# A change to a kernel

A Trainium2 kernel in raw Bass. Each change is traced through the code before it is run; then its result is given, and at the end why.

## The inputs

From the reference program:

~~~python
D_MODEL = 1024
BATCH = 1
SEQ = 128
DEPTH = 1
DEC_BATCH = 1
DEC_SEQ = 1024
PAST_LEN = 256
GRID_W = 64
MIX_WIDTH = D_MODEL
POOL_WIDTH = MIX_WIDTH // 4
POOL_WINDOWS = (2, 4, 8, 16)
N_POOL_GROUPS = len(POOL_WINDOWS)
POOL_GROUP = POOL_WIDTH // N_POOL_GROUPS
NA_WIDTH = MIX_WIDTH // 2
NA_HEAD_DIM = 64
NA_HEADS = NA_WIDTH // NA_HEAD_DIM
NA_ROWS = 8
NA_COLS = 16
Q_BLOCK = 128
DN_WIDTH = MIX_WIDTH - POOL_WIDTH - NA_WIDTH
DN_HEAD_DIM = 64
DN_HEADS = DN_WIDTH // DN_HEAD_DIM
DN_CONV = 4
DN_CHUNK = 64
N_EXPERTS = 16
N_EXPERT_GROUPS = 4
EXPERTS_PER_GROUP = N_EXPERTS // N_EXPERT_GROUPS
TOP_K = 2
D_EXPERT = 512
IN_SIZES = (POOL_WIDTH, NA_WIDTH, NA_WIDTH, NA_WIDTH, 3 * DN_WIDTH, DN_WIDTH, 2 * DN_HEADS, 2 * DN_HEADS)
IN_WIDTH = sum(IN_SIZES)
EPS = 1e-6
F32 = jnp.float32
kernel_name = 'hybrid_pool_natten_deltanet_moe_diffusion_step'
~~~

The reference program's inputs, by name, type and shape:

~~~text
x_prompt: float32 [1, 128, 1024]
x_sample: float32 [1, 1024, 1024]
cache_na_k: float32 [1, 1, 8, 256, 64]
cache_na_v: float32 [1, 1, 8, 256, 64]
state_dn: float32 [1, 1, 2, 4, 64, 64]
c: float32 [1, 1024]
c_ctx: float32 [1024]
norm1_g: float32 [1, 1024]
norm2_g: float32 [1, 1024]
w_ada: float32 [1, 1024, 6144]
b_ada: float32 [1, 6144]
w_in: float32 [1, 1024, 2832]
w_out: float32 [1, 1024, 1024]
w_pool: float32 [1, 4, 64, 64]
pool_scale: float32 [1, 256]
q_norm_g: float32 [1, 64]
k_norm_g: float32 [1, 64]
rpb: float32 [1, 8, 15, 31]
dn_conv_w: float32 [1, 4, 768]
dn_a_log: float32 [1, 2, 4]
dn_dt_bias: float32 [1, 2, 4]
dn_norm_g: float32 [1, 64]
w_router: float32 [1024, 16]
b_router: float32 [16]
w_gate: float32 [1, 16, 1024, 512]
w_up: float32 [1, 16, 1024, 512]
w_down: float32 [1, 16, 512, 1024]
~~~

## The kernel

This version passes the check below. Parts that the changes do not touch are left out, as marked.

~~~python
import concourse.bass as bass
from concourse import mybir
F32 = mybir.dt.float32
U32 = mybir.dt.uint32
F32R = mybir.dt.float32r
ALU = mybir.AluOpType
ACT = mybir.ActivationFunctionType
AX = mybir.AxisListType
P = 128
D = 1024
KD = D // P
CTX, LAT = 128, 1024
N_TOK = CTX + LAT
NT = N_TOK // P
POOL_W, NA_W, DN_W = 256, 512, 256
HEAD = 64
# ... lines 17 to 30 left out
POOL_ROW = POOL_LAT + LAT + POOL_PAD
CONV_CTX = 1
CONV_LAT = CONV_CTX + CTX + 2 + 1
# ... lines 34 to 39 stand in the diff
SLOTS = N_EXP * CAP + OVER * P
COL_POOL = 0
COL_Q = COL_POOL + POOL_W
# ... lines 43 to 57 left out
THIRD = N_TOK // 3
# ... lines 59 to 73 left out
def load_projection(sp, s, d, g):
    col, width = GROUPS[g][:2]
    src = d["w_in"][0].rearrange("(k p) n -> p k n", p=P)[:, :, col:col + width]
# ... lines 77 to 79 left out
def views(nc, s):
# ... lines 81 to 83 left out
    def view(at, *shape):
        n = 1
        for x in shape:
            n *= x
        assert at + n <= s.WORDS, (at, n)
        v = arena[:, at:at + n]
        if len(shape) == 2:
            v = v.rearrange("p (a b) -> p a b", a=shape[0])
        elif len(shape) == 3:
            v = v.rearrange("p (a b c) -> p a b c", a=shape[0], b=shape[1])
        return v
    def parts(name, at, *shape, dtype=F32R):
        n = 1
        for x in shape:
            n *= x
        v = nc.alloc_sbuf_tensor_at(name, [P, n], dtype, offset=base + 4 * at)[:, :]
        return v.rearrange("p (a b) -> p a b", a=shape[0]) if len(shape) == 2 else v
    s.view = view
# ... lines 102 to 104 left out
    s.ident, s.tri_f, s.tri_b, s.block = cst("ident"), cst("tri_f"), cst("tri_b"), cst("block")
# ... lines 106 to 108 left out
    s.colmask, s.before, s.ones = cst("colmask"), cst("before"), cst("ones")
    s.grid16, s.token, s.count, s.spare = cst("grid16"), cst("token"), cst("count"), cst("spare")
    at = CST_W
# ... lines 112 to 115 left out
    s.ss = view(at, NT); at += NT
    s.rstd = view(at, NT); at += NT
# ... lines 118 to 132 left out
    s.hT_whole = [parts(f"hT_whole{i}", 43992 + 3072 * i, KD, THIRD, dtype=F32) for i in range(3)]
    s.hT_low = [parts(f"hT_low{i}", 43992 + 3072 * i, KD, THIRD) for i in range(3)]
# ... lines 135 to 140 left out
    s.w_whole, s.w_low, s.w_high = [], [], []
    for g, (_, width, _, _, x_at, high_at) in enumerate(GROUPS):
        s.w_whole.append(parts(f"w_whole{g}", x_at, KD, width, dtype=F32))
        s.w_low.append(parts(f"w_low{g}", x_at, KD, width))
        s.w_high.append(parts(f"w_high{g}", high_at, KD, width))
    s.x_all = view(21604, NT, D)
    s.qT = view(37876, 4, N_TOK)
    s.kT = view(42484, 4, N_TOK)
# ... lines 149 to 158 left out
    s.late_part = [view(42500 + 512 * i, 512) for i in range(2)]
# ... lines 160 to 165 left out
    s.o_naT = view(3072, 4, N_TOK)
    s.o_dn = view(7680, NT, DN_W)
    s.k_half, s.v_half = view(21640, NT, DN_W), view(23944, NT, DN_W)
    at = 26248
# ... lines 170 to 183 left out
    at = 37876
# ... lines 185 to 194 left out
    assert at + 1792 <= 52000
    s.pool_a, s.pool_b = view(19288, POOL_ROW), view(20464, POOL_ROW)
    s.pool_rc = [view(9984, POOL_ROW), view(52000, POOL_ROW)]
# ... lines 198 to 214 stand in the diff
    s.b_router = view(at, N_EXP); at += 16
    s.slot_idx = view(at, SLOTS // P).bitcast(U32); at += SLOTS // P
    s.slot_w, s.slot_w_ctx = [view(at + SLOTS // P * i, SLOTS // P) for i in range(2)]; at += 2 * (SLOTS // P)
    s.over_table = view(at, OVER + 1).bitcast(U32); at += OVER + 1
    assert at <= 52736
    at = 27648
# ... lines 221 to 247 left out
    s.unit_low = [parts(f"unit_low{i}", 3072 + 2048 * i, 2048) for i in range(UNIT_X)]
    s.unit_high = [parts(f"unit_high{i}", 17408 + 2048 * i, 2048) for i in range(UNIT_H)]
    s.hg_rows = view(49960, 2, D)
    s.hgT_high = [parts(f"hgT_high{i}", at, KD, CAP) for i, at in enumerate((31744, 45864))]
    s.hgT_low = [parts(f"hgT_low{i}", at, KD, CAP) for i, at in enumerate((33792, 47912))]
    s.hid_high = parts("hid_high", 35840, 4, CAP)
    s.hid_low = parts("hid_low", 36864, 4, CAP)
    s.hid_whole = [view(38400 + 256 * i, CAP) for i in range(2)]
    s.y_rows = [view(38912 + 1024 * i, D) for i in range(3)]
# ... lines 257 to 262 left out
def stage_front(nc, s, d):
    sem = s.sem
# ... lines 265 to 270 left out
    xn_ready, turned, n_act, n_dve, n_high, n_low = [sem("n1_" + n) for n in ("ready", "turned", "act_out", "dve_out", "high", "low")]
    product, act_out, dve_out, padded, v_stored = sem("proj_product"), sem("proj_act_out"), sem("proj_dve_out"), sem("proj_padded"), s.out_sem["v_stored"]
    high_done, low_done, low_pool = sem("w_high"), sem("w_low"), sem("w_low_pool")
    w0_in, w0_high = [sem(f"w0_in{h}") for h in range(2)], sem("w0_high")
    HALF = [slice(h * KD // 2, (h + 1) * KD // 2) for h in range(2)]
# ... lines 276 to 283 left out
    for g, (_, width, kind, first, _, _) in enumerate(GROUPS):
# ... lines 285 to 309 left out
        g, wc, (t0, n), _ = units[i]
# ... lines 311 to 314 left out
    with nc.Block() as block:
        @block.sync
        def _(sp):
# ... lines 318 to 320 left out
            for t in range(NT):
# ... lines 322 to 326 left out
                sp.dma_start(s.x_all[:, t, :], src).then_inc(s.x_in[t], 16)
# ... lines 328 to 330 left out
            for g in range(2, len(GROUPS)):
                if FREE_AFTER[g] is not None:
                    sp.wait_ge(product, last_of[FREE_AFTER[g]] + 1)
# ... lines 334 to 343 left out
        def _(pool):
            pool.wait_ge(w0_high, 2)
            nc.gpsimd.tensor_tensor(s.w_low[0][:, HALF[1]], s.w_whole[0][:, HALF[1]], s.w_high[0][:, HALF[1]].bitcast(F32),
                                    ALU.subtract).then_inc(low_pool, 1)
            pool.wait_ge(mod_turned, NB)
            for at, n in ((0, 1), (CONV_CTX + CTX, 3), (CONV_LAT + LAT, 2)):
                nc.gpsimd.memset(s.qkv_fm[:, :, at:at + n], 0.0).then_inc(padded, 1)
            pool.wait_ge(high_done, 1)
            nc.gpsimd.tensor_tensor(s.w_low[1], s.w_whole[1], s.w_high[1].bitcast(F32), ALU.subtract).then_inc(low_pool, 1)
            pool.wait_ge(product, LAST_V + 1)
            for at, n in ((0, POOL_PAD), (POOL_CTX + CTX, POOL_PAD), (POOL_LAT + LAT, POOL_PAD)):
                nc.gpsimd.memset(s.pool_fm[:, :, at:at + n], 0.0)
        @block.scalar
        def _(act):
            def split(g):
                act.wait_ge(s.w_loaded[g], 16)
                if HIGH_AFTER[g] is not None:
                    act.wait_ge(product, last_of[HIGH_AFTER[g]] + 1)
                nc.scalar.copy(s.w_high[g], s.w_whole[g]).then_inc(high_done, 1)
            def evict(i):
                act.wait_ge(product, i + 1)
# ... lines 365 to 367 left out
            def square(t):
                act.wait_ge(s.x_in[t], 16)
                if t >= 1:
                    act.wait_ge(squared[0], count_squares(t)[0])
                nc.scalar.activation(s.junk1, s.x_all[:, t, :], ACT.Square, accum_out=s.ss[:, t:t + 1]).then_inc(squared[0], 1)
            def deviate(t):
                who = 1 if t in SQUARES_DVE else 0
                act.wait_ge(squared[who], count_squares(t)[who] + 1)
                nc.scalar.activation(s.rstd[:, t:t + 1], s.ss[:, t:t + 1], ACT.Sqrt, bias=s.epsc, scale=1.0 / D).then_inc(std_done, 1)
# ... lines 377 to 399 left out
            for h in range(2):
                act.wait_ge(w0_in[h], 16)
                nc.scalar.copy(s.w_high[0][:, HALF[h]], s.w_whole[0][:, HALF[h]]).then_inc(w0_high, 1)
            for t in range(NT):
# ... lines 404 to 415 left out
                nc.scalar.copy(tile_of_third(s.hT_high, t), tile_of_third(s.hT_whole, t)).then_inc(n_high, 1)
# ... lines 417 to 437 left out
        def _(dve):
            def split(g):
                dve.wait_ge(high_done, g)
                nc.vector.tensor_tensor(s.w_low[g], s.w_whole[g], s.w_high[g].bitcast(F32), ALU.subtract).then_inc(low_done, 1)
            def evict(i):
                dve.wait_ge(product, i + 1)
# ... lines 444 to 446 left out
            def square(t):
                dve.wait_ge(s.x_in[t], 16)
                if count_squares(t)[1] >= 1:
                    dve.wait_ge(squared[1], count_squares(t)[1])
                nc.vector.scalar_tensor_tensor(s.junk1_dve, s.x_all[:, t, :], 1.0, s.x_all[:, t, :], ALU.mult, ALU.mult,
                                               accum_out=s.ss[:, t:t + 1]).then_inc(squared[1], 1)
            def scale_rows(t):
                dve.wait_ge(std_done, t + 1)
                nc.vector.reciprocal(s.rstd[:, t:t + 1], s.rstd[:, t:t + 1]).then_inc(rstd_done, 1)
# ... lines 456 to 479 left out
            nc.vector.tensor_tensor(s.w_low[0][:, HALF[0]], s.w_whole[0][:, HALF[0]], s.w_high[0][:, HALF[0]].bitcast(F32),
                                    ALU.subtract).then_inc(low_done, 1)
            dve.wait_ge(mod_done, 3)
            for t in range(NT):
# ... lines 484 to 492 left out
                nc.vector.tensor_tensor(tile_of_third(s.hT_low, t), tile_of_third(s.hT_whole, t),
                                        tile_of_third(s.hT_high, t).bitcast(F32), ALU.subtract).then_inc(n_low, 1)
# ... lines 495 to 594 left out
    sem = s.sem
# ... lines 596 to 603 left out
        def _(sp):
            for i in range(2):
                rows = slice(i * P, (i + 1) * P)
                sp.dma_start(s.kc_tm[:, i, :].rearrange("p (h d) -> p h d", h=NA_H),
                             d["cache_na_k"][0, 0, :, rows, :].rearrange("h p d -> p h d")).then_inc(cache_in, 16)
                sp.dma_start(s.vc_tm[:, i, :].rearrange("p (h d) -> p h d", h=NA_H),
                             d["cache_na_v"][0, 0, :, rows, :].rearrange("h p d -> p h d")).then_inc(cache_in, 16)
            sp.dma_start(s.kgain_row, d["k_norm_g"].to_broadcast([P, HEAD])).then_inc(gain_in, 16)
            sp.wait_ge(kn_done, 1)
            sp.dma_start(d["out_k"][0, 0].rearrange("h p d -> p h d"),
                         s.kn_ctx.rearrange("p (h d) -> p h d", h=NA_H)).then_inc(kn_stored, 16)
            sp.wait_ge(kn_stored, 16)
        @block.scalar
        def _(act):
            for j, (t, w) in enumerate(tiles):
                if j >= 2:
                    act.wait_ge(summed, j - 1)
                nc.scalar.activation(s.sq_ring[j % 2], tm[w][:, t, :], ACT.Square).then_inc(squared, 1)
            act.wait_ge(summed, len(tiles))
            nc.scalar.activation(s.qk_r, s.qk_ss, ACT.Sqrt, bias=s.epsc, scale=1.0 / HEAD).then_inc(std_done, 1)
            for i in range(2):
                act.wait_ge(kc_turned, i + 1)
                nc.scalar.copy(s.kcT[:, :, i * P:(i + 1) * P], s.bank[4 + i].rearrange("p (a b) -> p a b", a=4)).then_inc(kc_out, 1)
            for j, (t, w) in enumerate(tiles):
                act.wait_ge(turned, j + 1)
                dst = (s.qT, s.kT)[w][:, :, t * P:(t + 1) * P]
                nc.scalar.activation(dst, s.bank[j % 4].rearrange("p (a b) -> p a b", a=4), ACT.Copy,
                                     scale=(s.qgain, s.kgain)[w]).then_inc(out, 1)
# ... lines 632 to 650 left out
        def _(pe):
            pe.wait_ge(cache_in, 64)
            for i in range(2):
                for hp in range(4):
                    tr = nc.tensor.transpose(s.bank[4 + i][:, hp * P:(hp + 1) * P], s.kc_tm[:, i, hp * P:(hp + 1) * P], s.ident)
                tr.then_inc(kc_turned, 1)
            for j, (t, w) in enumerate(tiles):
                pe.wait_ge(scaled, j + 1)
                if j >= 4:
                    pe.wait_ge(out, j - 3)
                for hp in range(4):
                    tr = nc.tensor.transpose(s.bank[j % 4][:, hp * P:(hp + 1) * P], tm[w][:, t, hp * P:(hp + 1) * P], s.ident)
                tr.then_inc(turned, 1)
# ... lines 664 to 672 left out
def stage_attention(nc, s, d):
    sem = s.sem
# ... lines 675 to 691 left out
        t, r0, n, _ = tiles[q]
# ... lines 693 to 703 left out
        at = 2 * (j % 4) + par
        return v[:, at:at + 1]
    with nc.Block() as block:
        @block.sync
        def _(sp):
            sp.wait_ge(s.rpb_stored, 16)
            for h in range(NA_H):
                if h == 4:
                    load_late(sp, s, d, 0)
                if h >= 4:
                    sp.wait_ge(neg_max, NA_H + 2 * (Q - 1) * (h // 2 - 1))
                    sp.wait_ge(bias_ready, h - 3)
                for a in range(2):
                    src = bass.AP(tensor=d["rpb_rows"].tensor, offset=(h * 15 + 1 - a) * RPB_ROW + 15,
                                  ap=[[RPB_W - 1, GRID], [RPB_ROW, 14], [1, GRID]])
                    sp.dma_start(s.bias[h % 4][a * GRID:(a + 1) * GRID], src).then_inc(bias_in[h % 4], 16)
# ... lines 720 to 737 left out
        def _(act):
# ... lines 739 to 742 left out
            def weigh(j, par):
                act.wait_ge(neg_max, 2 * j + par + 1)
                w = weights(j, par)[:, 0:width(pairs[j][1])]
                nc.scalar.activation(w, w, ACT.Exp, scale=-1.0, bias=column(s.at_nm, j, par),
                                     accum_out=column(s.at_sum, j, par)).then_inc(weighted, 1)
# ... lines 748 to 756 left out
        def _(dve):
# ... lines 758 to 774 left out
            def biased_max(j, par):
# ... lines 776 to 788 left out
                else:
# ... lines 790 to 796 left out
                    nc.vector.tensor_scalar(w[:, 0:PAST], scores(par)[:, 0:PAST], 1.0, m1, ALU.mult, ALU.min,
                                            accum_out=nm).then_inc(neg_max, 1)
# ... lines 799 to 822 left out
        def _(pe):
# ... lines 824 to 855 left out
            def mix(j):
# ... lines 857 to 885 left out
def stage_dn_prepare(nc, s, d):
# ... lines 887 to 889 left out
    sem = s.sem
# ... lines 891 to 899 left out
    half = (slice(0, HEAD), slice(HEAD, P))
    FILLS = [(u, min(2, NT - 2 * u)) for u in range((NT + 1) // 2)]
    with nc.Block() as block:
# ... lines 903 to 986 left out
        def _(act):
            def late_part(i):
                act.wait_ge(rows_done, i + 1)
                if i >= 2:
                    act.wait_ge(rows_summed, i - 1)
                nc.scalar.copy(s.late_part[i % 2], s.bank[6 + i % 2]).then_inc(part_out, 1)
# ... lines 993 to 1107 left out
def stage_dn_scan(nc, s, d):
    sem = s.sem
# ... lines 1110 to 1115 left out
    dec_done, decT_done, eb_done, x_out, w_out = [both(n) for n in ("dec_done", "decT_done", "eb_done", "x_out", "w_out")]
# ... lines 1117 to 1120 left out
    half = (slice(0, HEAD), slice(HEAD, P))
# ... lines 1122 to 1160 left out
    with nc.Block() as block:
        @block.sync
        def _(sp):
            for r in range(2):
                for par, rows in enumerate(half):
                    sp.dma_start(s.state[3][rows, r * P:(r + 1) * P].rearrange("k (p v) -> k p v", p=2),
                                 d["state_dn"][0, 0, r].rearrange("(p par) k v -> par k p v", par=2)[par]).then_inc(state_in, 16)
            for c in range(2):
                sp.dma_start(s.pool_rc[c], d["pool_counts"][:, c]).then_inc(counts_in, 16)
            sp.wait_ge(s_ready, 2)
            for r in range(2):
                for par, rows in enumerate(half):
                    sp.dma_start(d["out_state"][0, 0, r].rearrange("(p par) k v -> par k p v", par=2)[par],
                                 s.state[2][rows, r * P:(r + 1) * P].rearrange("k (p v) -> k p v", p=2)).then_inc(state_out, 16)
            sp.wait_ge(state_out, 64)
# ... lines 1176 to 1307 left out
        def _(dve):
# ... lines 1309 to 1331 left out
            def first_z(n):
# ... lines 1333 to 1337 left out
                nc.vector.tensor_tensor(z, s.ident64.unsqueeze(1).to_broadcast([P, 8, HEAD]), z, ALU.subtract).then_inc(z_ready[n % 2], 1)
# ... lines 1339 to 1345 left out
            def next_z(n, m):
# ... lines 1347 to 1351 left out
                nc.vector.tensor_tensor(x.Z if m < LEVELS else kept(n).Z, x.Z, b, ALU.subtract).then_inc(z_ready[n % 2], 1)
# ... lines 1353 to 1426 left out
        def _(pe):
            BLOCKS = [(p, c) for p in range(2) for c in range(2)]
            def spread_g(n):
                m = turns(n)
                pe.wait_ge(stepped[n % 2], m + 1)
                if m >= 1:
                    pe.wait_ge(w_out[n % 2], m)
# ... lines 1434 to 1488 left out
            def make_w(n):
# ... lines 1490 to 1492 left out
                for k in range(8):
                    cols = slice(HEAD * k, HEAD * k + HEAD)
# ... lines 1495 to 1497 left out
            def make_v(i):
                n, b = i // 2, s.bank[6]
                if i % 2 == 0:
                    pe.wait_ge(w_out[n % 2], turns(n) + 1)
# ... lines 1502 to 1508 left out
                for r in range(2):
                    for p in range(2):
                        k = block_of(n, r, p, chunk(i, r))
                        cols, to = slice(HEAD * k, HEAD * k + HEAD), slice(HEAD * (2 * r + p), HEAD * (2 * r + p) + HEAD)
# ... lines 1513 to 1527 left out
            def make_o(i):
# ... lines 1529 to 1536 left out
                for r in range(2):
                    for p in range(2):
                        k, at = block_of(n, r, p, chunk(i, r)), HEAD * (2 * r + p)
                        cols = slice(HEAD * k, HEAD * k + HEAD)
                        for rows in half:
                            nc.tensor.matmul(b[rows, cols], kept(n).qd[rows, cols], state_read(i)[rows, at:at + HEAD], start=True, stop=False)
                        for rows in half:
                            mm = nc.tensor.matmul(b[rows, cols], kept(n).attT[rows, cols], s.v_new[i % 2][rows, at:at + HEAD], start=False, stop=True)
                mm.then_inc(o_made, 1)
            for g, ns in enumerate(GROUPS_OF):
# ... lines 1547 to 1562 left out
                for m in range(1, LEVELS + 1):
# ... lines 1564 to 1587 left out
                    elif g >= 1 and m == 4:
# ... lines 1589 to 1605 left out
                make_o(i)
def stage_output(nc, s, d):
    sem = s.sem
# ... lines 1609 to 1615 stand in the diff
    h_turned, h_act, h_dve, logits_done = sem("h2_turned"), sem("h2_act_out"), sem("h2_dve_out"), sem("logits_done")
    router_bias_in = sem("router_bias_in")
    o4 = s.o_dn.rearrange("p t (h d) -> p (t h) d", h=DN_H)
    sq4 = s.big_a.rearrange("p (t d) -> p t d", d=HEAD)
    sides = (slice(0, HEAD), slice(HEAD, P))
    z_chunks = [(p, t) for p in range(2) for t in range(NT)]
# ... lines 1622 to 1629 stand in the diff
            for g in range(4):
                sp.dma_start(s.w_pool[HEAD * (g % 2):HEAD * (g % 2 + 1), g // 2, :], d["w_pool"][0, g]).then_inc(wp_in, 16)
            with nc.allow_non_contiguous_dma(reason="gain onto partitions"):
# ... lines 1633 to 1652 stand in the diff
                    sp.wait_ge(finished, 1)
                    sp.wait_ge(z_turned, len(z_fills))
                    for c in range(2):
                        sp.dma_start(s.b2_row[:, c, :], d["mod_rows"][c:c + 1, 3 * D:4 * D].to_broadcast([P, D])).then_inc(rows_in, 16)
# ... lines 1657 to 1673 stand in the diff
            for i, (c, (_, t0, n)) in enumerate(maps):
                act.wait_ge(mapped, i + 1)
                nc.scalar.activation(s.o_poolT[:, c, t0:t0 + n], s.bank[i][:, 0:n], ACT.Copy, scale=s.pscale[:, c:c + 1]).then_inc(pool_out, 1)
            for i, fill in enumerate(z_fills):
                p, t = fill[0]
                act.wait_ge(z_turned, i + 1)
                nc.scalar.activation(s.zT[:, p, t * P:(t + len(fill)) * P], s.bank[6 + i % 2][:, 0:len(fill) * P], ACT.Silu).then_inc(z_done, 1)
            def h2_out(t):
                act.wait_ge(h_turned, t + 1)
# ... lines 1683 to 1693 stand in the diff
            h2_out(NT - 1)
        @block.tensor
        def _(pe):
            def turn(t):
                if t >= 1:
                    pe.wait_ge(dn_out, t)
                for p in range(2):
                    for c in range(2):
                        cols = slice((2 * p + c) * HEAD, (2 * p + c + 1) * HEAD)
                        for rows in sides:
# ... lines 1704 to 1719 stand in the diff
                if t >= 1:
                    pe.wait_ge(h_act, t)
                    pe.wait_ge(h_dve, t)
                for k in range(KD):
                    tr = nc.tensor.transpose(s.bank[5 + k // 4][:, (k % 4) * P:(k % 4 + 1) * P],
                                             s.h2_ring[t % 2][:, k * P:(k + 1) * P], s.ident)
# ... lines 1726 to 1736 left out
            for i, (c, (at, _, n)) in enumerate(maps):
                for half in range(2):
                    rows = slice(half * HEAD, (half + 1) * HEAD)
                    mm = nc.tensor.matmul(s.bank[i][rows, 0:n], s.w_pool[rows, c, :], s.pool_fm[rows, c, at:at + n], start=True, stop=True)
                mm.then_inc(mapped, 1)
            for i, fill in enumerate(z_fills):
                if i >= 2:
                    pe.wait_ge(z_done, i - 1)
                for j, (p, t) in enumerate(fill):
                    tr = nc.tensor.transpose(s.bank[6 + i % 2][:, j * P:(j + 1) * P], s.zba[:, t, p * P:(p + 1) * P], s.ident)
                tr.then_inc(z_turned, 1)
            pe.wait_ge(pool_out, len(maps))
            early(0)
            pe.wait_ge(finished, 1)
            turn(0)
            for t in range(NT):
# ... lines 1753 to 1759 stand in the diff
                if t >= 2:
                    logits(t - 2)
# ... lines 1762 to 1765 left out
        def _(dve):
# ... lines 1767 to 1779 left out
            nc.vector.tensor_tensor(o4, o4, s.fin_r.unsqueeze(2).to_broadcast([P, NT * DN_H, HEAD]), ALU.mult).then_inc(finished, 1)
            def turned_out(t):
                dve.wait_ge(turned, t + 1)
                if t == 0:
                    dve.wait_ge(gain_in, 32)
# ... lines 1785 to 1790 stand in the diff
                nc.vector.reciprocal(s.rstd[:, t:t + 1], s.rstd[:, t:t + 1]).then_inc(n2_rstd, 1)
                if t == 0:
                    dve.wait_ge(rows_in, 96)
                    for i in range(2):
                        nc.vector.scalar_tensor_tensor(s.a2_row[:, i, :], s.a2_row[:, i, :], 1.0, s.n2_row, ALU.add, ALU.mult).then_inc(a_done, 1)
                    dve.wait_ge(a_done, 2)
                if t >= 2:
# ... lines 1798 to 1804 stand in the diff
            def h2_out(t):
                dve.wait_ge(h_turned, t + 1)
# ... lines 1807 to 1824 stand in the diff
            h2_out(NT - 1)
def stage_route(nc, s, d):
    sem = s.sem
# ... lines 1828 to 1834 left out
    with nc.Block() as block:
        @block.sync
        def _(sp):
            for i in range(2):
                cols = slice(5 * D + i * 512, 5 * D + (i + 1) * 512)
                sp.dma_start(s.g2_ring[i], d["w_ada"][0].rearrange("(k p) n -> p k n", p=P)[:, :, cols]).then_inc(g2_in, 16)
            sp.dma_start(s.g2_bias, d["b_ada"][:, 5 * D:6 * D].to_broadcast([P, D])).then_inc(b_in2, 16)
            for j in range(UNIT_X):
                load_unit(sp, s, d, j)
        @block.gpsimd
        def _(pool):
            pool.wait_ge(cols_found, 1)
            for which in range(2):
                part = slice(which * NT, (which + 1) * NT)
                nc.gpsimd.tensor_tensor(s.id_col[:, part], s.in_col[:, part], s.token.unsqueeze(2).to_broadcast([P, NT, SLOTS // P]),
                                        ALU.mult).then_inc(ids_ready, 1)
            pool.wait_ge(index_ready, 1)
            for i in range(2):
                nc.gpsimd.indirect_dma_start(out=s.hg_rows[:, i, :], out_offset=None, in_=d["h2_rows"],
                                             in_offset=bass.IndirectOffsetOnAxis(ap=s.slot_idx[:, i:i + 1], axis=0)).then_inc(s.first_rows, 16)
        @block.scalar
        def _(act):
            nc.scalar.activation(R["score"], s.bank[7][:, 0:NT * N_EXP], ACT.Sigmoid).then_inc(sig_done, 1)
            act.wait_ge(wide_set, 1)
            nc.scalar.copy(s.g2_wide[:, :, 0:2], s.silu).then_inc(wide_done, 1)
            for i in range(2):
                act.wait_ge(g2_done, i + 1)
                nc.scalar.copy(s.g2_part[i], s.bank[i]).then_inc(g2_out, 1)
            for j in range(AHEAD):
                act.wait_ge(s.unit_in[j], 16)
                nc.scalar.copy(s.unit_high[j], s.unit_x[j]).then_inc(first_high, 1)
# ... lines 1866 to 1892 left out
        def _(dve):
# ... lines 1894 to 1992 left out
            for c in range(2):
                for i in range(2):
                    cols = slice(i * 512, (i + 1) * 512)
                    dve.wait_ge(g2_summed, 2 * c + i + 1)
                    nc.vector.tensor_tensor(s.g2_row[:, c, cols], s.bank[G2_BANK[c][i]], s.g2_bias[:, cols], ALU.add).then_inc(g2_ready, 1)
# ... lines 1998 to 2002 left out
def unit_source(d, j):
    e, half = j // UNITS, (j % UNITS) // 2 % 2
    kind = ("w_gate", "w_up", "w_gate", "w_up", "w_down", "w_down")[j % UNITS]
    if kind == "w_down":
        half = j % 2
# ... lines 2008 to 2013 left out
def stage_experts(nc, s, d):
    sem = s.sem
# ... lines 2016 to 2022 left out
    def high(j, n):
        return s.unit_high[j % UNIT_H].rearrange("p (k n) -> p k n", n=n)
    def low(j, n):
# ... lines 2026 to 2034 left out
    with nc.Block() as block:
        @block.sync
        def _(sp):
            for j in range(UNIT_X, N_UNITS):
                multiplied(sp, j - UNIT_X)
                load_unit(sp, s, d, j)
        @block.gpsimd
        def _(pool):
# ... lines 2043 to 2050 left out
            for e in range(N_EXP):
                if e + 2 < N_EXP:
                    gather(e + 2)
                for i in range(2):
# ... lines 2055 to 2058 left out
                    nc.gpsimd.indirect_dma_start(out=d["y_rows"], out_offset=bass.IndirectOffsetOnAxis(ap=s.slot_idx[:, v:v + 1], axis=0),
                                                 in_=s.y_rows[v % 3], in_offset=None, compute_op=ALU.add).then_inc(y_added, 16)
            pool.wait_ge(y_added, 16 * 2 * N_EXP)
        @block.scalar
        def _(act):
            def split(j):
# ... lines 2065 to 2069 left out
                nc.scalar.copy(s.unit_high[j % UNIT_H], s.unit_x[j % UNIT_X]).then_inc(high_done, 1)
# ... lines 2071 to 2076 left out
            def hid_split(u):
                act.wait_ge(hid_done, u + 1)
                nc.scalar.copy(s.hid_high[:, u % FB, :], s.hid_whole[u % 2]).then_inc(hid_high, 1)
# ... lines 2080 to 2097 left out
        def _(dve):
            def split(j):
# ... lines 2100 to 2102 left out
                nc.vector.tensor_tensor(s.unit_low[j % UNIT_X], s.unit_x[j % UNIT_X], s.unit_high[j % UNIT_H].bitcast(F32), ALU.subtract).then_inc(low_done, 1)
            def turned_out(e):
                for i in range(2):
                    for b in range(2):
                        dve.wait_ge(rows_high, 4 * e + 2 * i + b + 1)
                        cols = slice(i * P, (i + 1) * P)
                        nc.vector.tensor_tensor(s.hgT_low[e % 2][:, 4 * b:4 * b + 4, cols], s.bank[2 * i + b].rearrange("p (a b) -> p a b", a=4),
                                                s.hgT_high[e % 2][:, 4 * b:4 * b + 4, cols].bitcast(F32), ALU.subtract).then_inc(rows_low, 1)
            def hid_split(u):
                dve.wait_ge(hid_high, u + 1)
                nc.vector.tensor_tensor(s.hid_low[:, u % FB, :], s.hid_whole[u % 2], s.hid_high[:, u % FB, :].bitcast(F32),
                                        ALU.subtract).then_inc(hid_low, 1)
# ... lines 2115 to 2145 left out
        def _(pe):
# ... lines 2147 to 2162 left out
            def gate_up_half(e, h):
# ... lines 2164 to 2167 left out
                for k, f in order:
                    for w in range(2):
                        cols = slice(f * P, (f + 1) * P)
# ... lines 2171 to 2177 left out
            def down(e):
                j = UNITS * e + 4
                pe.wait_ge(low_done, j + 2 - AHEAD)
                for i in range(2):
# ... lines 2182 to 2186 left out
                    for f in range(FB):
# ... lines 2188 to 2190 left out
                        for half in range(2):
                            cols = slice(half * 512, (half + 1) * 512)
# ... lines 2193 to 2206 left out
def stage_further(nc, s, d):
# ... lines 2208 to 2212 left out
    sem = s.sem
    idx_in, w_in, rows_in, turned, out = sem("fu_idx"), sem("fu_w"), sem("fu_rows"), sem("fu_turned"), sem("fu_out")
    gate_up, silu_done, hid_ready, down, y_ready, stored, w_ready = [sem("fu_" + n) for n in ("gate_up", "silu", "hid", "down", "y", "stored", "weight")]
    counted = [idx_in, w_in, turned, out, gate_up, silu_done, hid_ready, down, y_ready, w_ready]
    with nc.If(n_over > 0):
        with nc.Fori(0, OVER) as o:
            with nc.Block() as block:
                @block.sync
                def _(sp):
                    e = sp.value_load(s.over_table[0:1, bass.ds(o, 1)], min_val=0, max_val=N_EXP - 1)
                    for j, kind in enumerate(kinds):
                        src = d[kind][0].rearrange("e (k p) n -> p (e k) n", p=P)
                        k = src.shape[1] // N_EXP
                        sp.dma_start(Wv[j], src[:, bass.ds(e * k, k), :]).then_inc(w_in, 16)
                @block.gpsimd
                def _(pool):
                    nc.gpsimd.tensor_copy(s.further_idx, s.slot_idx[:, bass.ds(first // P + o, 1)]).then_inc(idx_in, 1)
                    pool.wait_ge(idx_in, 1)
                    nc.gpsimd.indirect_dma_start(out=s.hg[0][:, 0, :], out_offset=None, in_=d["h2_rows"],
                                                 in_offset=bass.IndirectOffsetOnAxis(ap=s.further_idx, axis=0)).then_inc(rows_in, 16)
                    pool.wait_ge(y_ready, 2)
                    nc.gpsimd.indirect_dma_start(out=d["y_rows"], out_offset=bass.IndirectOffsetOnAxis(ap=s.further_idx, axis=0),
                                                 in_=s.y_ring[0], in_offset=None, compute_op=ALU.add).then_inc(stored, 16)
                    pool.wait_ge(stored, o * 16 + 16)
# ... lines 2237 to 2257 left out
                def _(act):
                    act.wait_ge(turned, 1)
                    for half in range(2):
                        nc.scalar.copy(s.hgT[0][:, 4 * half:4 * half + 4, 0:P], s.bank[half].rearrange("p (a b) -> p a b", a=4)).then_inc(out, 1)
                    for f in range(FB):
                        act.wait_ge(gate_up, f + 1)
                        nc.scalar.activation(s.further_gate[:, f, :], s.bank[2 + f][:, 0:P], ACT.Silu).then_inc(silu_done, 1)
                @block.vector
                def _(dve):
                    for f in range(FB):
                        dve.wait_ge(silu_done, f + 1)
                        nc.vector.tensor_tensor(s.hid[0][:, f, 0:P], s.further_gate[:, f, :], s.bank[2 + f][:, P:2 * P], ALU.mult).then_inc(hid_ready, 1)
                    nc.vector.tensor_copy(s.further_w, s.slot_w[:, bass.ds(first // P + o, 1)]).then_inc(w_ready, 1)
                    dve.wait_ge(w_ready, 1)
                    dve.wait_ge(down, 1)
                    for half in range(2):
                        cols = slice(half * 512, (half + 1) * 512)
                        nc.vector.scalar_tensor_tensor(s.y_ring[0][:, cols], s.bank[6 + half], s.further_w, s.g2_row[:, 1, cols],
                                                       ALU.mult, ALU.mult).then_inc(y_ready, 1)
# ... lines 2277 to 2319 left out
        for at, n in ((POOL_CTX, CTX), (POOL_LAT, LAT)):
# ... lines 2321 to 2335 left out
def declare(nc, inputs):
# ... lines 2337 to 2355 left out
    s.out_sem = {name: nc.alloc_semaphore(name) for name in ("v_stored", "kn_stored", "state_out", "x1_stored", "y_added")}
    s.x_in = [nc.alloc_semaphore(f"x_in{i}") for i in range(NT)]
# ... lines 2358 to 2365 left out
    s.bank = [psum[:, 512 * i:512 * (i + 1)] for i in range(8)]
    s.grams = [psum[:, 512 * (3 * i + 1):512 * (3 * i + 3)].rearrange("p (a b) -> p a b", a=8) for i in range(2)]
    s.conv = psum[:, 2048:2048 + CONV_ROW - 3]
    s.pair = [psum[:, 1024 * i:1024 * (i + 1)] for i in range(4)]
# ... lines 2370 to 2372 left out
    def sem(name):
        held.append(nc.alloc_semaphore(name))
        return held[-1]
    s.sem = sem
# ... lines 2377 to 2389 left out
~~~

## The check

Each version is built for the chip and then run in the instruction-level simulator with its race detector on. The run must end, and the outputs must be finite and agree with the reference within bounds. A version can fail by a data race, a semaphore race, a deadlock, NaN or inf, wrong values, a read of memory that it has not written, or a refusal by the build. The simulator fills memory that was never written with NaN and refuses most reads of bytes that still belong to an earlier tile.

## Change 1, to the kernel above

~~~diff
--- before.py
+++ after.py
@@ -34,6 +34,7 @@
 CONV_ROW = CONV_LAT + LAT + 2
 CAP = 256
 UNITS = 6
+EARLY = 6
 AHEAD = 2
 UNIT_X, UNIT_H = 7, 6
 OVER = (2 * N_TOK - 2 * CAP) // P
@@ -198,17 +199,23 @@
     s.zT = view(12288, 2, N_TOK)
     s.o_poolT = view(14656, 2, N_TOK)
     s.o_dnT = view(16960, 2, N_TOK)
-    s.w_pool = view(47348, 2, HEAD)
-    s.w_out = view(21604, KD, D)
+    s.w_pool = view(12032, 2, HEAD)
+    s.w_out = view(21608, KD, D)
+    s.w_out_low = [parts(f"w_out_low{k}", 21608 + 1024 * k, D) for k in range(KD)]
+    s.o_naT_whole, s.o_poolT_whole, s.o_dnT_whole = [parts(n, at, c, N_TOK, dtype=F32) for n, at, c in
+                                                     (("o_naT_whole", 3072, 4), ("o_poolT_whole", 14656, 2), ("o_dnT_whole", 16960, 2))]
+    s.w_out_high = [parts(f"w_out_high{k}", 44832 + 1024 * k if k < 7 else 29800, D) for k in range(KD)]
+    s.mix_early_high = [parts(f"mix_early_high{i}", at, EARLY, P) for i, at in enumerate((43808, 33752, 30824))]
+    s.mix_late_high = [parts(f"mix_late_high{i}", at, KD - EARLY, P) for i, at in enumerate((44576, 34520))]
+    s.o_naT_low, s.o_poolT_low, s.o_dnT_low = parts("o_naT_low", 3072, 4, N_TOK), parts("o_poolT_low", 14656, 2, N_TOK), parts("o_dnT_low", 16960, 2, N_TOK)
+    s.gate_out = view(42784, D)
     s.g1_row = view(31700, 2, D)
     s.xr_ring = [view(19264 + D * i, D) for i in range(2)]
-    s.x1 = view(42784, NT, D)
     s.h2T_ring = [view(9984 + D * i, KD, P) for i in range(2)]
     s.a2_row = view(35428, 2, D)
     s.b2_row = view(37476, 2, D)
     s.n2_row = view(39524, D)
     s.w_router = view(40548, KD, N_EXP)
-    s.junk2 = view(33748, D)
     s.h2_ring = [view(40676 + D * i, D) for i in range(2)]
     s.g2_ring = [view(17408 + 4096 * i, KD, 512) for i in range(2)]
     at = 52000
@@ -1609,7 +1616,7 @@
     wp_in, mapped, pool_out = sem("w_pool_in"), sem("pool_mapped"), sem("pool_out")
     gain_in, squared, summed, std_done, chain, z_turned, z_done = [sem("fin_" + n) for n in ("gain", "sq", "sum", "std", "chain", "z_turned", "z")]
     finished, turned, dn_out = sem("dn_finished"), sem("mix_turned"), sem("mix_out")
-    w_in, g_in, x_in = [sem(f"w_out_in{i}") for i in range(2)], sem("g1_in"), [sem(f"xr_in{i}") for i in range(2)]
+    w_in, g_in, x_in = [sem(f"w_out_in{i}") for i in range(KD // 2)], sem("g1_in"), [sem(f"xr_in{i}") for i in range(2)]
     product, gated, added = sem("out_product"), sem("out_gated"), sem("out_added")
     rows_in, n2_squared, n2_std, n2_rstd, a_done, h_half, h_ready = [sem("n2_" + n) for n in ("in", "sq", "std", "rstd", "a", "half", "ready")]
     h_stored, x_stored = [sem(f"h2_stored{i}") for i in range(2)], s.out_sem["x1_stored"]
@@ -1622,8 +1629,18 @@
     z_fills = [z_chunks[i:i + 3] for i in range(0, 2 * NT, 3)]
     spans = [(POOL_CTX, 0, CTX), (POOL_LAT, CTX, 512), (POOL_LAT + 512, CTX + 512, 512)]
     maps = [(c, span) for c in range(2) for span in spans]
-    mix = [s.o_poolT[:, c] for c in range(2)] + [s.o_naT[:, c] for c in range(4)] + [s.o_dnT[:, c] for c in range(2)]
-    EARLY = 6
+    w_high_act, w_high_dve, w_low_pool, w_low_dve = [sem("w_out_" + n) for n in ("high_act", "high_dve", "low_pool", "low_dve")]
+    early_high, early_low, late_high, late_low = [sem("mix_" + n) for n in ("early_high", "early_low", "late_high", "late_low")]
+    mix_low = [s.o_poolT_low[:, c] for c in range(2)] + [s.o_naT_low[:, c] for c in range(4)] + [s.o_dnT_low[:, c] for c in range(2)]
+    x1 = lambda t: s.xr_ring[t % 2]
+    def early_parts(t):
+        cols, high = slice(t * P, (t + 1) * P), s.mix_early_high[t % 3]
+        return [(high[:, 0:2], s.o_poolT_whole[:, :, cols], s.o_poolT_low[:, :, cols]), (high[:, 2:EARLY], s.o_naT_whole[:, :, cols], s.o_naT_low[:, :, cols])]
+    def late_part(t):
+        cols = slice(t * P, (t + 1) * P)
+        return s.mix_late_high[t % 2], s.o_dnT_whole[:, :, cols], s.o_dnT_low[:, :, cols]
+    def mix_high(t, k):
+        return s.mix_early_high[t % 3][:, k] if k < EARLY else s.mix_late_high[t % 2][:, k - EARLY]
     with nc.Block() as block:
         @block.sync
         def _(sp):
@@ -1633,20 +1650,21 @@
                 for rows in sides:
                     sp.dma_start(s.fin_gain[rows], d["dn_norm_g"].rearrange("a p -> p a")).then_inc(gain_in, 16)
             wv = d["w_out"][0].rearrange("(k p) n -> p k n", p=P)
-            for half in range(2):
-                sp.dma_start(s.w_out[:, :, half * 512:(half + 1) * 512], wv[:, :, half * 512:(half + 1) * 512]).then_inc(w_in[half], 16)
+            for q in range(KD // 2):
+                sp.dma_start(s.w_out[:, 2 * q:2 * q + 2], wv[:, 2 * q:2 * q + 2]).then_inc(w_in[q], 16)
             for c in range(2):
                 sp.dma_start(s.g1_row[:, c, :], d["mod_rows"][c:c + 1, 2 * D:3 * D].to_broadcast([P, D])).then_inc(g_in, 16)
             def store_h2(t):
                 sp.wait_ge(h_ready, t + 1)
-                sp.dma_start(d["y_rows"][t * P:(t + 1) * P, :], s.x1[:, t, :]).then_inc(x_stored, 16)
+                sp.dma_start(d["y_rows"][t * P:(t + 1) * P, :], x1(t)).then_inc(x_stored, 16)
                 if t == 0:
-                    sp.dma_start(d["y_rows"][N_TOK:N_TOK + P, :], s.x1[:, t, :]).then_inc(x_stored, 16)
+                    sp.dma_start(d["y_rows"][N_TOK:N_TOK + P, :], x1(t)).then_inc(x_stored, 16)
                     sp.dma_start(d["h2_rows"][N_TOK:N_TOK + P, :], s.h2_ring[0]).then_inc(h_stored[0], 16)
                 sp.dma_start(d["h2_rows"][t * P:(t + 1) * P, :], s.h2_ring[t % 2]).then_inc(h_stored[t % 2], 16)
             for t in range(NT):
                 if t >= 2:
-                    sp.wait_ge(added, t - 1)
+                    store_h2(t - 2)
+                    sp.wait_ge(x_stored, 16 * t)
                 src = d["x_prompt"][0] if t == 0 else d["x_sample"][0, (t - 1) * P:t * P, :]
                 sp.dma_start(s.xr_ring[t % 2], src).then_inc(x_in[t % 2], 16)
                 if t == 1:
@@ -1657,17 +1675,31 @@
                         sp.dma_start(s.a2_row[:, c, :], d["mod_rows"][c:c + 1, 4 * D:5 * D].to_broadcast([P, D])).then_inc(rows_in, 16)
                     sp.dma_start(s.n2_row, d["norm2_g"].to_broadcast([P, D])).then_inc(rows_in, 16)
                     sp.dma_start(s.w_router, d["w_router"].rearrange("(k p) e -> p k e", p=P)).then_inc(rows_in, 16)
-                if t >= 3:
-                    store_h2(t - 3)
-            for t in range(NT - 3, NT):
+            for t in range(NT - 2, NT):
                 store_h2(t)
             sp.dma_start(s.b_router, d["b_router"].rearrange("(a e) -> a e", a=1).to_broadcast([P, N_EXP])).then_inc(router_bias_in, 16)
             sp.wait_ge(router_bias_in, 16)
             for i in range(2):
                 sp.wait_ge(h_stored[i], 16 * (len(range(i, NT, 2)) + 1 - i))
             sp.wait_ge(x_stored, 16 * (NT + 1))
+        @block.gpsimd
+        def _(pool):
+            pool.wait_ge(w_high_dve, 2)
+            for k in range(2):
+                nc.gpsimd.tensor_tensor(s.w_out_low[k], s.w_out[:, k], s.w_out_high[k].bitcast(F32), ALU.subtract).then_inc(w_low_pool, 1)
         @block.scalar
         def _(act):
+            def high_early(t):
+                if t >= 3:
+                    act.wait_ge(product, t - 2)
+                for high, whole, _ in early_parts(t):
+                    nc.scalar.copy(high, whole).then_inc(early_high, 1)
+            def high_late(t):
+                act.wait_ge(dn_out, t + 1)
+                if t >= 2:
+                    act.wait_ge(product, t - 1)
+                high, whole, _ = late_part(t)
+                nc.scalar.copy(high, whole).then_inc(late_high, 1)
             nc.scalar.activation(s.big_a, s.o_dn.rearrange("p t c -> p (t c)"), ACT.Square).then_inc(squared, 1)
             act.wait_ge(summed, 1)
             nc.scalar.activation(s.fin_r, s.fin_r, ACT.Sqrt, bias=s.epsc, scale=1.0 / (HEAD * HEAD)).then_inc(std_done, 1)
@@ -1683,11 +1715,23 @@
                 if t >= 2:
                     act.wait_ge(logits_done, t - 1)
                 nc.scalar.copy(s.h2T_ring[t % 2][:, 0:4], s.bank[5].rearrange("p (a b) -> p a b", a=4)).then_inc(h_act, 1)
+            act.wait_ge(pool_out, len(maps))
+            high_early(0)
+            for k in range(4, KD):
+                act.wait_ge(w_in[k // 2], 16)
+                nc.scalar.copy(s.w_out_high[k], s.w_out[:, k]).then_inc(w_high_act, 1)
+            act.wait_ge(finished, 1)
+            high_early(1)
+            high_late(0)
             for t in range(NT):
                 if t >= 1:
                     h2_out(t - 1)
+                if t + 1 < NT:
+                    high_late(t + 1)
+                if t + 2 < NT:
+                    high_early(t + 2)
                 act.wait_ge(added, t + 1)
-                nc.scalar.activation(s.junk2, s.x1[:, t, :], ACT.Square, accum_out=s.ss[:, t:t + 1]).then_inc(n2_squared, 1)
+                nc.scalar.activation(s.gate_out, x1(t), ACT.Square, accum_out=s.ss[:, t:t + 1]).then_inc(n2_squared, 1)
                 act.wait_ge(n2_squared, t + 1)
                 nc.scalar.activation(s.rstd[:, t:t + 1], s.ss[:, t:t + 1], ACT.Sqrt, bias=s.epsc, scale=1.0 / D).then_inc(n2_std, 1)
             nc.scalar.activation(s.warm, s.epsc, ACT.Sigmoid)
@@ -1704,16 +1748,30 @@
                             mm = nc.tensor.matmul(s.bank[4][rows, cols], s.o_dn[rows, t, cols], s.ident64[rows, :], start=True, stop=True)
                 mm.then_inc(turned, 1)
             def products(t, chunks):
-                for half in range(2):
+                cols = slice(t * P, (t + 1) * P)
+                for k in chunks:
                     if t == 0:
-                        pe.wait_ge(w_in[half], 16)
-                    for k in chunks:
-                        mm = nc.tensor.matmul(s.bank[2 * (t % 2) + half], mix[k][:, t * P:(t + 1) * P],
-                                              s.w_out[:, k, half * 512:(half + 1) * 512], start=(k == 0), stop=(k == KD - 1))
+                        if k < 2:
+                            pe.wait_ge(w_low_pool, k + 1)
+                        elif k < 4:
+                            pe.wait_ge(w_high_dve, k + 1)
+                            pe.wait_ge(w_low_dve, k - 1)
+                        else:
+                            pe.wait_ge(w_high_act, k - 3)
+                            pe.wait_ge(w_low_dve, k - 1)
+                    for half in range(2):
+                        n = slice(half * 512, (half + 1) * 512)
+                        out = s.bank[2 * (t % 2) + half]
+                        nc.tensor.matmul(out, mix_high(t, k), s.w_out_high[k][:, n], start=(k == 0), stop=False)
+                        nc.tensor.matmul(out, mix_high(t, k), s.w_out_low[k][:, n], start=False, stop=False)
+                    for half in range(2):
+                        n = slice(half * 512, (half + 1) * 512)
+                        mm = nc.tensor.matmul(s.bank[2 * (t % 2) + half], mix_low[k][:, cols], s.w_out_high[k][:, n], start=False, stop=(k == KD - 1))
                 return mm
             def early(t):
                 if t >= 2:
                     pe.wait_ge(gated, t - 1)
+                pe.wait_ge(early_low, 2 * t + 2)
                 products(t, range(EARLY))
             def turn_h2(t):
                 pe.wait_ge(h_ready, t + 1)
@@ -1753,7 +1811,7 @@
                 if t + 1 < NT:
                     early(t + 1)
                     turn(t + 1)
-                pe.wait_ge(dn_out, t + 1)
+                pe.wait_ge(late_low, t + 1)
                 products(t, range(EARLY, KD)).then_inc(product, 1)
                 if t >= 1:
                     turn_h2(t - 1)
@@ -1785,6 +1843,16 @@
                     dve.wait_ge(z_done, len(z_fills))
                 nc.vector.scalar_tensor_tensor(s.o_dnT[:, :, t * P:(t + 1) * P], s.bank[4][:, 0:256].rearrange("p (a b) -> p a b", a=2),
                                                s.fin_gain, s.zT[:, :, t * P:(t + 1) * P], ALU.mult, ALU.mult).then_inc(dn_out, 1)
+            def low_early(t):
+                for i, (high, whole, low) in enumerate(early_parts(t)):
+                    dve.wait_ge(early_high, 2 * t + i + 1)
+                    nc.vector.tensor_tensor(low, whole, high.bitcast(F32), ALU.subtract).then_inc(early_low, 1)
+            def low_late(t):
+                dve.wait_ge(late_high, t + 1)
+                high, whole, low = late_part(t)
+                nc.vector.tensor_tensor(low, whole, high.bitcast(F32), ALU.subtract).then_inc(late_low, 1)
+            def w_low(k):
+                nc.vector.tensor_tensor(s.w_out_low[k], s.w_out[:, k], s.w_out_high[k].bitcast(F32), ALU.subtract).then_inc(w_low_dve, 1)
             def norm(t):
                 c = min(t, 1)
                 dve.wait_ge(n2_std, t + 1)
@@ -1798,7 +1866,7 @@
                     dve.wait_ge(h_stored[t % 2], 16 * (t // 2 + 1 - t % 2))
                     dve.wait_ge(h_turned, t - 1)
                 dve.wait_ge(n2_rstd, t + 1)
-                nc.vector.scalar_tensor_tensor(s.h2_ring[t % 2], s.x1[:, t, :], s.rstd[:, t:t + 1], s.a2_row[:, c, :],
+                nc.vector.scalar_tensor_tensor(s.h2_ring[t % 2], x1(t), s.rstd[:, t:t + 1], s.a2_row[:, c, :],
                                                ALU.mult, ALU.mult).then_inc(h_half, 1)
                 dve.wait_ge(h_half, t + 1)
                 nc.vector.tensor_tensor(s.h2_ring[t % 2], s.h2_ring[t % 2], s.b2_row[:, c, :], ALU.add).then_inc(h_ready, 1)
@@ -1807,18 +1875,35 @@
                 if t >= 2:
                     dve.wait_ge(logits_done, t - 1)
                 nc.vector.tensor_copy(s.h2T_ring[t % 2][:, 4:8], s.bank[6].rearrange("p (a b) -> p a b", a=4)).then_inc(h_dve, 1)
+            for k in range(4):
+                dve.wait_ge(w_in[k // 2], 16)
+                nc.vector.tensor_copy(s.w_out_high[k], s.w_out[:, k]).then_inc(w_high_dve, 1)
+            for k in range(2, 4):
+                dve.wait_ge(w_high_dve, k + 1)
+                w_low(k)
+            low_early(0)
+            for k in range(4, KD):
+                dve.wait_ge(w_high_act, k - 3)
+                w_low(k)
+            low_early(1)
             turned_out(0)
+            low_late(0)
             dve.wait_ge(g_in, 32)
             for t in range(NT):
                 if t >= 1:
                     norm(t - 1)
                 if t + 1 < NT:
                     turned_out(t + 1)
+                    low_late(t + 1)
+                if t + 2 < NT:
+                    low_early(t + 2)
                 dve.wait_ge(product, t + 1)
-                nc.vector.tensor_tensor(s.x1[:, t, :], s.pair[t % 2], s.g1_row[:, min(t, 1), :], ALU.mult).then_inc(gated, 1)
+                if t >= 1:
+                    dve.wait_ge(n2_squared, t)
+                nc.vector.tensor_tensor(s.gate_out, s.pair[t % 2], s.g1_row[:, min(t, 1), :], ALU.mult).then_inc(gated, 1)
                 dve.wait_ge(gated, t + 1)
                 dve.wait_ge(x_in[t % 2], 16 * (t // 2 + 1))
-                nc.vector.tensor_tensor(s.x1[:, t, :], s.x1[:, t, :], s.xr_ring[t % 2], ALU.add).then_inc(added, 1)
+                nc.vector.tensor_tensor(x1(t), s.gate_out, x1(t), ALU.add).then_inc(added, 1)
                 if t >= 1:
                     h2_out(t - 1)
             norm(NT - 1)
~~~

### Trace

1. The diff, hunk by hunk.
   - `EARLY = 6` becomes a module constant.
   - Views: `w_pool` moves to 12032 and `w_out` to 21608. `w_out_low`, `w_out_high`, `mix_early_high` (3 slots), `mix_late_high` (2 slots), the whole and low aliases and `gate_out` are new. `s.x1` and `junk2` go.
   - Semaphores: `w_in` becomes four, and eight are added.
   - Helpers: `x1(t)` is now `xr_ring[t % 2]`.
   - Sync: `w_out` loads in row pairs, and the x ring waits on `x_stored`.
   - A gpsimd block is added.
   - Scalar: high parts. Tensor: three products per term, waiting on `early_low` and `late_low`. Vector: low parts, `gate_out`, in-place `x1`.

2. Does the new layout collide with itself? In words:
   - `h2T_ring` ends at 12032, `w_pool` is 12032..12160, `zT` starts at 12288.
   - `o_poolT` 14656..16960, `o_dnT` ..19264, `xr_ring` ..21312, `w_out` 21608..29800.
   - `w_out_high[7]` 29800..30824, `mix_early_high[2]` 30824..31592, `g1_row` 31700..33748.
   - `mix_early_high[1]` 33752..34520, `mix_late_high[1]` ..34776, `a2_row` 35428.
   - `h2_ring` ends at 42724, `gate_out` 42784..43808, `mix_early_high[0]` ..44576, `mix_late_high[0]` ..44832, `w_out_high[0..6]` 44832..52000.

   These are disjoint, and all lie under the small views from 52000.

3. Do the new writes hit inputs still being read (`pool_fm`, `zba`, `big_a`), whose views are left out? Scalar writes its highs only after `pool_out` and every `z_turned`, so the tensor engine has read `pool_fm` and `zba` by then. `big_a` is summed before `act.wait_ge(summed, 1)` passes.
   Vector writes `w_out_high[0..3]`, 44832..48928, without waiting for the maps. `kT` occupied 42484..47092 in attention, and `hT_low` occupied 43992 upward throughout the projections that fill `pool_fm`. Both make it unlikely that `pool_fm` or `zba` lies there. The exact lines are left out, so no collision is shown.

4. Are the operands legal? Each new float32r tensor is written by a copy or subtract under a float32r name, and both matmul operands are float32r. The gpsimd subtract touches SBUF only. The in-place subtract `low = whole - high` covers identical bytes element by element. The element-aligned starts satisfy the rule.

5. Weight splits, with numbers. Vector copies k=0..3 after `w_in[0]` and `w_in[1]`, each one DMA of 16. Gpsimd waits for `w_high_dve` 2, then lowers k=0,1. Vector lowers k=2,3, then k=4..7 after `w_high_act` 1..4, so `w_low_dve` ends at 6. Tensor waits: k=2 needs `w_low_dve` 1, k=3 needs 2, k=4 needs `w_high_act` 1 and `w_low_dve` 3, k=7 needs 4 and 6. All match. For k<2, `w_low_pool` implies the high copy.

6. Accumulation. For t=0 each of banks 0 and 1 gets `start=True` only at k=0's high-high product. Every later one has start false, and stop comes on the low-high product at k=7. `early(1)` opens banks 2 and 3, and `turn` uses bank 4. The Trainium skill's PSUM page says that a first matmul clears bits over its own bank and quadrants, so these groups do not disturb each other. The maps used banks 0 to 5, and `pool_out` closes that reuse.

7. Mix splits. `early_high` rises by 2 per tile. `low_early(t)` waits for 2t+1 and 2t+2, and `early(t)` for `early_low` 2t+2. Slot reuse: `high_early(3)` rewrites slot 0 after `product` 1, which follows tile 0's last matmul, and that matmul followed tile 0's subtraction. `high_late(2)` likewise waits for `product` 1. The last trips are `high_early(8)` with `product` 6 and `high_late(8)` with `product` 7, as required.

8. Can the new order deadlock? Start: scalar does `high_early(0)`, highs 4..7, then `high_early(1)`. Vector follows with `low_early(0)`, lows 4..7 and `low_early(1)`. Tensor runs `early(0)` and `turn(0)`, vector `turned_out(0)`, scalar `high_late(0)`, vector `low_late(0)`. No cycle.
   - Loop 0: tensor `early(1)` and `turn(1)` need `early_low` 4 and `dn_out` 1. Both exist. Vector makes `dn_out` 2, scalar `high_late(1)` and `high_early(2)`. Then `product` 1, `added` 1.
   - Loop t: scalar's `h2_out(t-1)` comes before `high_late(t+1)`. It needs `h_turned` t, hence `products(t)` and `h_ready` t. `products(t)` needs `late_low` t+1; `early(t+1)` before it needs `gated` t and `early_low` 2t+4. All come from loop t-1. `norm(t-1)` runs first in vector's loop t. So scalar reaches `high_late(t+1)`, and vector's wait for it ends.
   - At t=8 no further split is requested.

9. The residual ring. Trip t=2 issues `store_h2(0)`, whose `h_ready` 1 depends on `norm(0)`, then waits for `x_stored` 32. Tile 0 posts two stores, exactly 32. At t=3 the total is 48, and at t=8 it is 128 from eight stores. Each wait takes the full total issued, so partial DMA completions cannot meet it early, which is the hazard that the Trainium skill's DMA page describes. `h_ready` also follows scalar's `Square` read through `n2_std`, so the reload is ordered after every reader. `norm(t-1)` needing `h_stored` of tile t-3 is fed at sync trip t-1. No cycle appears. The final wait of 160 equals ten stores.

10. `gate_out` is shared by vector and scalar. Vector's write at t waits for `n2_squared` t, after scalar's junk output for t-1. Scalar's `Square` waits for `added` t+1, after vector's read. Vector's add waits for `gated` and `x_in`. The removed `junk2` loses no wait.

11. Remaining: the removed names `s.x1`, `junk2` and `mix` have no printed use elsewhere. High-high, high-low and low-high products keep nearly full precision, so values should stay in bounds. The riskiest access is vector's early write of `w_out_high[0..3]`, closed only as far as step 3 goes. Next is the ring reload, closed by `sp.wait_ge(x_stored, 16 * t)`. The forecast is a pass.

Verdict before the run: it passes the check (chance of passing: 82 in 100).

### Result

The version read memory that it had not written, or went out of bounds.

~~~text
RuntimeError: Attempt to read data for sbuf tensor o_poolT_whole_100 (id: 58) accessed memory that's potentially conflicting with
  - arena (line 83, 
~~~

## Trying a fix

The message says that a read through the tensor `o_poolT_whole` met bytes that may conflict with `arena`. It is cut after "line 83,". Scalar writes the pool map through `s.o_poolT`, an `arena` view at 14656. After `pool_out`, `high_early(0)` reads those bytes through `s.o_poolT_whole`, a separate `parts` allocation which nothing writes, so they still belong to `arena`. The change added that alias and put it in `early_parts`. The same slip stands in `late_part`: `turned_out` writes `s.o_dnT`. The `o_naT_whole` alias is likely the same, since the writer of `s.o_naT` is left out. The repair must read under the writing name. Reading the views, as `s.w_out` already is before `w_out_low` replaces it, mends all three without touching left-out writers.

~~~diff
--- before.py
+++ after.py
@@ -203,6 +203,4 @@
     s.w_out = view(21608, KD, D)
     s.w_out_low = [parts(f"w_out_low{k}", 21608 + 1024 * k, D) for k in range(KD)]
-    s.o_naT_whole, s.o_poolT_whole, s.o_dnT_whole = [parts(n, at, c, N_TOK, dtype=F32) for n, at, c in
-                                                     (("o_naT_whole", 3072, 4), ("o_poolT_whole", 14656, 2), ("o_dnT_whole", 16960, 2))]
     s.w_out_high = [parts(f"w_out_high{k}", 44832 + 1024 * k if k < 7 else 29800, D) for k in range(KD)]
     s.mix_early_high = [parts(f"mix_early_high{i}", at, EARLY, P) for i, at in enumerate((43808, 33752, 30824))]
@@ -1636,8 +1634,8 @@
     def early_parts(t):
         cols, high = slice(t * P, (t + 1) * P), s.mix_early_high[t % 3]
-        return [(high[:, 0:2], s.o_poolT_whole[:, :, cols], s.o_poolT_low[:, :, cols]), (high[:, 2:EARLY], s.o_naT_whole[:, :, cols], s.o_naT_low[:, :, cols])]
+        return [(high[:, 0:2], s.o_poolT[:, :, cols], s.o_poolT_low[:, :, cols]), (high[:, 2:EARLY], s.o_naT[:, :, cols], s.o_naT_low[:, :, cols])]
     def late_part(t):
         cols = slice(t * P, (t + 1) * P)
-        return s.mix_late_high[t % 2], s.o_dnT_whole[:, :, cols], s.o_dnT_low[:, :, cols]
+        return s.mix_late_high[t % 2], s.o_dnT[:, :, cols], s.o_dnT_low[:, :, cols]
     def mix_high(t, k):
         return s.mix_early_high[t % 3][:, k] if k < EARLY else s.mix_late_high[t % 2][:, k - EARLY]
~~~

The highs and lows now read the activations under the name that wrote them, at the same addresses and shapes, so no wait, count or space total changes. Each low then takes over only its own tile's columns, and no later whole read returns there. The remaining risk is a fault that the early stop hid: vector's early writes of `w_out_high[0..3]` over left-out views, or a read of mixed ownership. A pass is likelier than not. Chance of passing: 77 in 100.

The patched version was refused by the build.

~~~text
DOES NOT COMPILE: (TensorTensor: I-11714)Source Kernel "kernel:"File "kernel.py",line 1847 [INTERNAL_ERROR] [NCC_IBIR228] State buffer allocation failed: total size of tensors that need to be allocated in state buffer to execute I-11714 exceeds state buffer per-partition capacity.
Total accessed bytes per partition: 234344
Tensor details:
arena: 212832 Bytes per Partition and total of: 27242496 Bytes in SB
mix_early_high0_107: 3072 Bytes per Partition and total of: 393216 Bytes in SB
o_naT_low_112: 18432 Bytes per Partition and total of: 2359296 Bytes in SB
SB partition size: 229376
[cut]
~~~

### A second try, on top of the first

The first fault cannot be judged: the build now refuses the version before any run, so the first patch fell short. The build adds the full sizes of the tensors that one instruction accesses. The subtract in `low_early` reads `arena`, 212832 bytes per partition, and `mix_early_high0`, 3072, and writes `o_naT_low`, 4 x 1152 x 4 = 18432. That makes 234336, near the reported 234344, against 229376. The removed `s.o_naT_whole` alias had kept `arena` out of this instruction. The repair can keep the `arena` read and bring in less low storage. Two `o_naT_low` tensors of 9216 bytes, one subtract each, give 225120. The pool subtract has that same total, and the late and weight ones stay below. Three parts per tile then need threes in the `early_high` and `early_low` counts.

~~~diff
--- before.py
+++ after.py
@@ -206,5 +206,6 @@
     s.mix_early_high = [parts(f"mix_early_high{i}", at, EARLY, P) for i, at in enumerate((43808, 33752, 30824))]
     s.mix_late_high = [parts(f"mix_late_high{i}", at, KD - EARLY, P) for i, at in enumerate((44576, 34520))]
-    s.o_naT_low, s.o_poolT_low, s.o_dnT_low = parts("o_naT_low", 3072, 4, N_TOK), parts("o_poolT_low", 14656, 2, N_TOK), parts("o_dnT_low", 16960, 2, N_TOK)
+    s.o_naT_low = [parts(f"o_naT_low{i}", 3072 + 2 * N_TOK * i, 2, N_TOK) for i in range(2)]
+    s.o_poolT_low, s.o_dnT_low = parts("o_poolT_low", 14656, 2, N_TOK), parts("o_dnT_low", 16960, 2, N_TOK)
     s.gate_out = view(42784, D)
     s.g1_row = view(31700, 2, D)
@@ -1630,9 +1631,10 @@
     w_high_act, w_high_dve, w_low_pool, w_low_dve = [sem("w_out_" + n) for n in ("high_act", "high_dve", "low_pool", "low_dve")]
     early_high, early_low, late_high, late_low = [sem("mix_" + n) for n in ("early_high", "early_low", "late_high", "late_low")]
-    mix_low = [s.o_poolT_low[:, c] for c in range(2)] + [s.o_naT_low[:, c] for c in range(4)] + [s.o_dnT_low[:, c] for c in range(2)]
+    mix_low = [s.o_poolT_low[:, c] for c in range(2)] + [s.o_naT_low[c // 2][:, c % 2] for c in range(4)] + [s.o_dnT_low[:, c] for c in range(2)]
     x1 = lambda t: s.xr_ring[t % 2]
     def early_parts(t):
         cols, high = slice(t * P, (t + 1) * P), s.mix_early_high[t % 3]
-        return [(high[:, 0:2], s.o_poolT[:, :, cols], s.o_poolT_low[:, :, cols]), (high[:, 2:EARLY], s.o_naT[:, :, cols], s.o_naT_low[:, :, cols])]
+        return [(high[:, 0:2], s.o_poolT[:, :, cols], s.o_poolT_low[:, :, cols])] + [
+            (high[:, 2 * i + 2:2 * i + 4], s.o_naT[:, 2 * i:2 * i + 2, cols], s.o_naT_low[i][:, :, cols]) for i in range(2)]
     def late_part(t):
         cols = slice(t * P, (t + 1) * P)
@@ -1770,5 +1772,5 @@
                 if t >= 2:
                     pe.wait_ge(gated, t - 1)
-                pe.wait_ge(early_low, 2 * t + 2)
+                pe.wait_ge(early_low, 3 * t + 3)
                 products(t, range(EARLY))
             def turn_h2(t):
@@ -1844,5 +1846,5 @@
             def low_early(t):
                 for i, (high, whole, low) in enumerate(early_parts(t)):
-                    dve.wait_ge(early_high, 2 * t + i + 1)
+                    dve.wait_ge(early_high, 3 * t + i + 1)
                     nc.vector.tensor_tensor(low, whole, high.bitcast(F32), ALU.subtract).then_inc(early_low, 1)
             def low_late(t):
~~~

Every subtract with `arena` now totals at most 225120 bytes plus the few the message adds, under 229376. `early_high` and `early_low` rise by three per tile, and both waits follow: vector takes 3t+1 to 3t+3 and tensor 3t+3. Low chunks keep their addresses, 3072 and 5376. The remaining risk is a fault that neither try has reached in the simulator, above all vector's early high writes over left-out views. A pass stays likelier than not. Chance of passing: 77 in 100.

The patched version passed the check.

The run confirms both cures for the check: the reads under the arena names and the three-part split pass. They were tested only together and not run on a chip. Nothing of the change is given up. The first forecast's "no wait, count or space total changes" was false: `arena` entered the subtract's sum. "Every subtract with `arena`" reaches too far, since `s.unit_x` is left out. The `o_naT_whole` half guessed at a left-out writer. Early writes of `w_out_high[0..3]` raised no objection.

## Why change 1 failed

Two rules decide this case. The first is in the stated check: most reads through one tensor of bytes that still belong to another are refused. Before the change, the products took their stationary data from `s.o_poolT`, `s.o_naT` and `s.o_dnT` themselves, so the pool and delta-net parts were read under the name that wrote them.

The second is the build's, and its refusal shows it: it adds up the whole size of each tensor that one instruction accesses, however small the slice, and the sum must fit one partition of the state buffer. Removing the aliases put `arena` into the `o_naT` subtract, so its output had to become smaller tensors.

Addresses and values stay the same. `pool_out` and `dn_out` already order the pool and delta-net copies after their writes; the writer of `s.o_naT` is left out. The Trainium skill's SBUF page describes an operand as a start address with steps and counts, so a name does not reach the chip. The patch only quiets the check: the program computes the same values in the same bytes, with the `o_naT` part of each tile in two copies and two subtracts.

On a chip. Only the checker objects to this; by the code and the pages no harm to the result on a chip follows (not run).

The trace in hindsight. Step 4 went wrong. It says "Each new float32r tensor is written by a copy or subtract under a float32r name" and never asks the same of the new F32 tensors. Step 7 traced the splits by semaphore counts alone and never asked under which name `whole` had been written.

Three printed lines settle it: `parts` calls `nc.alloc_sbuf_tensor_at`, which makes a separate tensor, while the instructions that end in `pool_out` and `dn_out` write views of `arena`. With the stated refusal, that predicts the failure before the run.

Step 3's suspicion about the early writes of `w_out_high[0..3]` was not what the message reported, and the patched version passed with those writes unchanged. Step 11 still named them the riskiest access, put the ring reload next, and left out the alias reads. The slot, `product` and `x_stored` counts in steps 7 and 9 recount correctly.

The build's size limit was no fault of the changed version, which built and ran. It arose once the aliases were gone.

To carry over. When a change lays a new tensor name over bytes that another name fills, look for the writer under the new name before its first read. A semaphore that orders the write and the read does not satisfy this checker's ownership rule. When a repair swaps one name for another, add up the full sizes of the tensors that each instruction then touches.
